# A change to a kernel

A Trainium2 kernel in raw Bass. Each change is traced through the code before it is run; then its result is given, and at the end why.

## The inputs

From the reference program:

~~~python
D_MODEL = 1024
BATCH = 1
SEQ = 256
DEPTH = 2
HEAD_DIM = 64
BRANCH_WIDTH = D_MODEL
N_BRANCH = 3
SSM_INNER = BRANCH_WIDTH
SSM_HEAD_DIM = 64
SSM_HEADS = SSM_INNER // SSM_HEAD_DIM
SSM_GROUPS = 4
SSM_HEADS_PER_GROUP = SSM_HEADS // SSM_GROUPS
SSM_STATE = 128
SSM_CONV_DIM = SSM_INNER + 2 * SSM_GROUPS * SSM_STATE
CONV_WIDTH = 4
SSD_CHUNK = 128
SWA_HEADS = BRANCH_WIDTH // HEAD_DIM
SWA_KV_HEADS = 4
SWA_GROUP = SWA_HEADS // SWA_KV_HEADS
SWA_WINDOW = 128
SWA_BLOCK = 128
FOX_HEADS = BRANCH_WIDTH // HEAD_DIM
FOX_BLOCK = 128
ROPE_THETA = 10000.0
NORM_EPS = 1e-6
IN_SIZES = (SSM_CONV_DIM, SSM_INNER, SSM_HEADS,
            SWA_HEADS * HEAD_DIM, SWA_KV_HEADS * HEAD_DIM, SWA_KV_HEADS * HEAD_DIM, BRANCH_WIDTH,
            FOX_HEADS * HEAD_DIM, FOX_HEADS * HEAD_DIM, FOX_HEADS * HEAD_DIM, FOX_HEADS, BRANCH_WIDTH,
            N_BRANCH * D_MODEL)
N_IN = sum(IN_SIZES)
DEPTH_2 = 1
MEM_LEN = 256
SSM_WIDTH = 512
SSM_GROUP = 16
SSM_STATE_2 = 64
def setup_inputs(seed=0):
    out = dict(first_inputs(seed))
    for name, value in second_inputs(seed + 1).items():
        if name != "x":
            out[name + "_2"] = value
    return out
def setup_inputs(seed=0):
    import zlib
    import numpy as np
    out = dict(_drawn_inputs(seed))
    spreads = {}
    factors = {'sinks': 3.731,
     'g_mem_2': 8.0,
     'lam_re_2': 64.0,
     'log_dt_2': 173.504,
     'c_im_2': 28.816,
     'g_q_2': 26.126,
     'g_k_2': 35.378,
     'g_qm_2': 6.594,
     'g_km_2': 7.961,
     'b_group_2': 52.976,
     'b_expert_2': 36.951,
     'lam_im_2': 8.0,
     'b_re_2': 8.0,
     'b_im_2': 8.0,
     'c_re_2': 8.0,
     'w_glu_2': 4.385,
     'g_ffn_2': 6.909}
    for name, (base, spread) in spreads.items():
        noise = np.random.default_rng([zlib.crc32(name.encode()), seed]).standard_normal(out[name].shape)
        drawn = base * np.exp(spread * noise) if base else spread * noise
        out[name] = __import__('jax').numpy.asarray(drawn.astype(out[name].dtype))
    for name, factor in factors.items():
        out[name] = (out[name] * factor).astype(out[name].dtype)
    return out
~~~

## The kernel

This version passes the check below. Parts that the changes do not touch are left out, as marked.

~~~python
from contextlib import ExitStack
from dataclasses import dataclass
import numpy as np
import concourse.bass as bass
from concourse import mybir
F32 = mybir.dt.float32
F32R = mybir.dt.float32r
BF16 = mybir.dt.bfloat16
I32 = mybir.dt.int32
ALU = mybir.AluOpType
ACT = mybir.ActivationFunctionType
AX = mybir.AxisListType.X
ADD, SUB, MUL, MAX, MIN = ALU.add, ALU.subtract, ALU.mult, ALU.max, ALU.min
P = 128
D = 1024
S = 256
T = S // P
# ... lines 18 to 26 left out
CH = 512
# ... lines 28 to 42 left out
EXP, FF = 32, 512
NGRP, EPG = 4, 8
MORE = 3
BLOCKS = EXP + MORE
PAIRS = (BLOCKS + 1) // 2
UNITS_OF = 12
N_UNITS = UNITS_OF * BLOCKS
# ... lines 50 to 63 left out
    for _ in range(head):
# ... lines 65 to 71 left out
    for _ in main:
        pass
def run(steps):
    for _ in steps:
# ... lines 76 to 79 left out
        for _ in range(pieces):
            next(main)
    for _ in main:
        pass
def idle(n):
    for _ in range(n):
# ... lines 86 to 91 left out
    def __call__(self, sem, by=1):
        self.n[sem.name] = self.n.get(sem.name, 0) + by
        return self.n[sem.name]
class Own:
    def __init__(self, engine, sem):
        self.engine, self.sem, self.n = engine, sem, {}
        self.last = None
    def did(self, inst, sem=None, value=None):
        sem = self.sem if sem is None else sem
        if value is None:
            value = self.n.get(sem.name, 0) + 1
        self.n[sem.name] = value
        inst.then_inc(sem, 1)
        self.last = (sem, value)
    def prev(self):
        sem, value = self.last
        self.engine.wait_ge(sem, value)
class Banks:
    def __init__(self, slots):
        self.slots, self.at = slots, 0
# ... lines 112 to 145 left out
def build(nc, d, out):
    ctx = ExitStack()
    with ctx:
# ... lines 149 to 154 left out
        def sem(name):
            return ctx.enter_context(nc.semaphore(name))
        own_act, own_dve, own_pool = sem("act"), sem("dve"), sem("pool")
        in_ident, in_consts, in_cols, in_rows, in_mem, in_pos = (sem("in_" + n) for n in ("ident", "consts", "cols", "rows", "mem", "pos"))
        in_x = [sem(f"in_x{i}") for i in range(2)]
        in_rows2, in_final, in_glu, in_router, stored = (sem(n) for n in ("in_rows2", "in_final", "in_glu", "in_router", "stored"))
# ... lines 161 to 166 left out
        full = [sem(f"full{i}") for i in range(8)]
        drained = [sem(f"drained{i}") for i in range(8)]
# ... lines 169 to 180 left out
        quarter_scaled, quarter_used, x_final = sem("quarter_scaled"), sem("quarter_used"), sem("x_final")
        in_moe = [sem(f"in_moe{i}") for i in range(6)]
        m_hi, m_lo, m_used = sem("m_hi_made"), sem("m_lo_made"), sem("m_used")
        in_gain, ht_hi_made, ht_lo_made, mask_ready, slots_ready = (sem(n) for n in ("in_gain", "ht_hi_made", "ht_lo_made", "mask_ready", "slots_ready"))
# ... lines 185 to 190 stand in the diff
        h_hi, h_lo = sb("h_hi", KD * S, F32R), sb("h_lo", KD * S, F32R)
        y_hi, y_lo = sb("y_hi", KD * S, F32R), sb("y_lo", KD * S, F32R)
        merged = sb("merged", T * D)
# ... lines 194 to 196 left out
        bias_rows = [sb(f"bias{i}", CH) for i in range(2)]
# ... lines 198 to 200 left out
        scratch = [sb(f"scratch{i}", CH) for i in range(4)]
# ... lines 202 to 205 left out
        selmask = sb("selected_mask", T * S, BF16)
        bank_all = ctx.enter_context(nc.psum_tensor("bank", [P, 8 * CH], F32))
        banks = [bank_all[:, i * CH:(i + 1) * CH] for i in range(8)]
        ident, upto, ones_gt = consts[:, 0:128], consts[:, 128:256], consts[:, 256:512]
# ... lines 210 to 217 left out
        x3, m3 = tok(x_t[:, :]), tok(merged[:, :])
# ... lines 219 to 254 left out
        red_g = stat(T)
        g_gate, g_hot, key_g = stat(T), stat(T * NGRP), stat(T)
        ep = stat(T * EPG)
        by_group = stat(T * EXP)
        top1, top2, hot1, hot2, tot, key_1, key_2 = stat(T), stat(T), stat(T * EPG), stat(T * EPG), stat(T), stat(T), stat(T)
# ... lines 260 to 418 left out
        y_out = [merged[:, i * D:(i + 1) * D] for i in range(2)]
        slots = [over_tile(f"slots{i}", CH, f"scratch{i}")[:, :].rearrange("p (t b s) -> p t b s", t=T, b=2) for i in range(2)]
        router = by_k(R[1][:, 0:KD * (NGRP + EXP)], KD)
        gain_row = R[1][:, D:2 * D]
        place, value = (bias_rows[0][:, 72 * i:72 * i + 72].rearrange("p (t e) -> p t e", t=T) for i in range(2))
        both = bias_rows[0][:, 0:144].rearrange("p (q e) -> p q e", q=2 * T)
        more_hot = bias_rows[0][:, 144:240].rearrange("p (j e) -> p j e", j=MORE)
        chosen, second = (bias_rows[0][:, 240 + 64 * i:304 + 64 * i] for i in range(2))
        count, over, rank = (bias_rows[0][:, 368 + 32 * i:400 + 32 * i] for i in range(3))
        more_e = bias_rows[0][:, 464:467]
        row_f = bias_rows[0][:, 470:472]
        more_i = bias_rows[1][:, 0:MORE].bitcast(I32)
# ... lines 431 to 436 stand in the diff
            return [by_k(a[:, t, :], KD)[:, :, half * 64:(half + 1) * 64] for a in ht], apart(gained[:, t, half * CH:(half + 1) * CH], KD)
        def halves(n):
            hi, lo = w_halves[n % 4]
            _, cols, k = pieces[n]
            return tuple(a[:, 0:k * cols].rearrange("p (k n) -> p k n", k=k) for a in (hi, lo))
        def raw_of(n):
            c = (n % 6) * PK * CH
            _, cols, k = pieces[n]
            return w_raw[:, c:c + k * cols].rearrange("p (k n) -> p k n", k=k)
        acc, used_at, last_pv = {}, {}, {}
# ... lines 447 to 449 left out
        def tensor_program(e):
# ... lines 451 to 454 left out
            def take(ring, key):
                b = ring.turn()
                uses[b] += 1
                if uses[b] > 1:
                    e.wait_ge(drained[b], uses[b] - 1)
                acc[key] = (b, uses[b])
                return b, banks[b]
            def await_drained(key):
                b, n = acc[key]
                e.wait_ge(drained[b], n)
            def transposes(key, blocks, width=4, first=0):
                for g, b0 in enumerate(range(0, len(blocks), width), first):
# ... lines 467 to 469 left out
                    done.then_inc(full[b], 1)
# ... lines 471 to 504 left out
            def dense(chunks):
                for c in chunks:
# ... lines 507 to 510 left out
                    if c.out == "turned":
# ... lines 512 to 515 left out
                        done.then_inc(full[b], 1)
# ... lines 517 to 519 left out
                    if c.whole:
                        mine = []
                        for i in range(T * c.n_k // PK):
# ... lines 523 to 531 left out
                            if k0 + PK == c.n_k:
                                done.then_inc(full[b], 1)
# ... lines 534 to 547 left out
                    for k0 in range(0, c.n_k, c.pk):
# ... lines 549 to 552 left out
                        for t, (b, bank) in enumerate(got):
# ... lines 554 to 557 left out
                            if ends:
                                done.then_inc(full[b], 1)
# ... lines 560 to 564 left out
            def attention(tag, units, heads, dv, keys_of, products, rest, v_of, p_buf, pT_buf):
                per_bank = min(CH // dv, heads)
                filled = {}
                for i in range(len(units) + 2):
                    if i < len(units):
# ... lines 570 to 572 left out
                        last = [products(h0 + j, t, got[j][1][:, 0:keys], not rest) for j in range(2)]
                        for added in rest:
                            last = [added(h0 + j, t, got[j][1][:, 0:keys]) for j in range(2)]
                        for j in range(2):
                            last[j].then_inc(full[got[j][0]], 1)
                    if 1 <= i <= len(units):
# ... lines 579 to 586 left out
                        done.then_inc(full[b], 1)
                    if i >= 2:
# ... lines 589 to 592 left out
                        for j in range(2):
# ... lines 594 to 605 left out
                            if filled[g] == per_bank:
                                done.then_inc(full[b], 1)
                    yield
            def mamba(l):
                for half in range(2):
                    await_drained((((f"xbc{half}", l), 1), 1))
                    transposes(("raw", l, half), blocks_of(xbc[half], KD))
                    if half == 0:
# ... lines 614 to 617 left out
                        done.then_inc(full[b], 1)
# ... lines 619 to 628 left out
                e.matmul(bank[:, 16:32], upto, adt[:, 1, :], start=True, stop=True).then_inc(full[b], 1)
# ... lines 630 to 632 left out
                for g in range(0, GROUPS, 2):
# ... lines 634 to 636 left out
                    done.then_inc(full[b], 1)
                yield
                for t in range(T):
# ... lines 640 to 642 left out
                    done.then_inc(full[b], 1)
                yield
                todo = [(t, g) for t in range(T) for g in range(GROUPS)]
                for n in range(len(todo) + 1):
                    if n < len(todo):
# ... lines 648 to 652 left out
                        done.then_inc(full[b], 1)
                    if n >= 1:
# ... lines 655 to 664 left out
                        done.then_inc(full[b], 1)
# ... lines 666 to 688 left out
            def forget(l):
# ... lines 690 to 697 left out
                done.then_inc(full[b], 1)
# ... lines 699 to 745 left out
            def sparse():
# ... lines 747 to 751 left out
                for t in range(T):
                    for par in range(2):
# ... lines 754 to 757 left out
                        done.then_inc(full[b], 1)
# ... lines 759 to 778 left out
            def ssm():
# ... lines 780 to 782 left out
                def inputs(u):
                    k, j2 = divmod(u, 2)
                    e.wait_ge(in_b[k % 2], 32 * (k // 2 + 1))
                    for w in range(2):
# ... lines 787 to 789 left out
                        done.then_inc(full[b], 1)
                def outputs(k):
# ... lines 792 to 798 left out
                    done.then_inc(full[b], 1)
# ... lines 800 to 812 left out
                for k in range(0, 4, 2):
# ... lines 814 to 817 left out
                    done.then_inc(full[b], 1)
# ... lines 819 to 823 left out
            def route_quarter(q):
# ... lines 825 to 831 left out
                if q == 3:
                    done.then_inc(full[b], 1)
# ... lines 834 to 844 left out
            def moe():
                gate_up, down, turned, chosen_banks, misc = Banks([0, 1]), Banks([2, 3]), Banks([4]), Banks([5, 6]), Banks([7])
# ... lines 847 to 856 left out
                e.matmul(bank[:, 2 * EXP:3 * EXP], ones, m1, start=False, stop=True).then_inc(full[b], 1)
                def select(q, f, ring=chosen_banks):
# ... lines 859 to 864 left out
                    done.then_inc(full[b], 1)
                def rows_of(q):
# ... lines 867 to 871 left out
                    done.then_inc(full[b], 1)
                def turn_hidden(x):
# ... lines 874 to 877 left out
                    done.then_inc(full[b], 1)
# ... lines 879 to 886 left out
                for x in range(BLOCKS + 1):
                    for i in range(units_in(x)):
# ... lines 889 to 899 left out
                        if i == units_in(x) - 4 and x:
                            await_drained(("hid", x - 1))
                            got = [take(down, ("down", x - 1, n)) for n in range(2)]
                        e.wait_ge(m_lo, u + 1)
                        hi, lo = unit_halves(u)
                        if x < BLOCKS and i < 8:
# ... lines 906 to 914 left out
                        done.then_inc(m_used, 1)
# ... lines 916 to 918 left out
                            if f == 0:
                                e.wait_ge(slots_ready, q + 1)
                            select(q, f)
                        if x % 2 and i == 11 and q < PAIRS:
# ... lines 923 to 928 stand in the diff
                e.wait_ge(masks_made, 1)
                weave(dense(L[l]["mamba"]), mamba(l), n_pieces(L[l]["mamba"]), MAMBA)
                weave(dense(L[l]["window"]), window(l), n_pieces(L[l]["window"]), WINDOW)
                weave(dense(L[l]["forget"]), forget(l), n_pieces(L[l]["forget"]), FORGET)
                if l < LAYERS - 1:
                    weave(dense(L[l]["last"]), next_norm(l + 1), n_pieces(L[l]["last"]), NEXT)
                else:
                    weave(dense(L[l]["last"]), prepare(), n_pieces(L[l]["last"]), PREPARE)
# ... lines 937 to 943 left out
            weave(dense(e2["last"]), bridge(), n_pieces(e2["last"]), BRIDGE)
# ... lines 945 to 953 left out
        def vector_program(v):
# ... lines 955 to 957 left out
            def await_full(key):
                b, n = acc[key]
                v.wait_ge(full[b], n)
                return b, n, banks[b]
            def await_drained(key):
                b, n = acc[key]
                v.wait_ge(drained[b], n)
            def tt(out_, a, b, op, sem=None, value=None):
                o.did(v.tensor_tensor(out_, a, b, op), sem, value)
            def ts(out_, a, s1, s2, op0, op1=None, sem=None, value=None):
                o.did(v.tensor_scalar(out_, a, s1, s2, op0) if op1 is None else v.tensor_scalar(out_, a, s1, s2, op0, op1), sem, value)
            def stt(out_, a, s1, b, op0, op1, sem=None, value=None):
                o.did(v.scalar_tensor_tensor(out_, a, s1, b, op0, op1), sem, value)
# ... lines 971 to 994 left out
            def split_half(s, half):
                for j in range(T):
# ... lines 997 to 1000 left out
                    tt(by_k(scratch[2 + j][:, :], 4), by_k(bank[:, :], 4), bc(small_cols[:, s.col0 + 4 * half:s.col0 + 4 * half + 4], P), MUL, drained[b], n)
# ... lines 1002 to 1017 left out
            def do_split(s):
# ... lines 1019 to 1025 left out
                if s.col0 is None:
                    for g, (hi, lo), k in groups:
                        b, n, bank = await_full(("split", s.tag, g))
                        v.wait_ge(half_made, nx(half_made))
                        tt(lo, by_k(bank[:, 0:w * P], w), hi.bitcast(F32), SUB, drained[b], n)
                    return
                for g in range(len(groups) + 1):
                    if g < len(groups):
# ... lines 1034 to 1037 left out
                        tt(by_k(scratch[2 + g % 2][:, 0:w * P], w), by_k(bank[:, 0:w * P], w), bc(small_cols[:, s.col0 + k:s.col0 + k + w], P), MUL, drained[b], n)
# ... lines 1039 to 1042 left out
            def evict(c, tiles):
                for t in tiles if c.out != "turned" else ():
                    if c.out == "silu":
# ... lines 1046 to 1049 left out
                        stt(c.dst(t), e_t[:, 0:c.n], 1.0, bank[:, 0:c.n], ADD, MUL, drained[b], n)
                    elif c.out == "branch" and c.whole:
# ... lines 1052 to 1054 left out
                        if c.first:
                            stt(c.dst(t), g, 1.0, bank[:, :], ADD, MUL, drained[b], n)
                        else:
                            stt(g, g, 1.0, bank[:, :], ADD, MUL, drained[b], n)
                            o.prev()
                            tt(c.dst(t), c.dst(t), g, ADD, merged_ready)
                    elif c.out == "branch":
                        await_drained(((c.name[0], "gate", c.name[2]), t))
                        b, n, bank = await_full((c.name, t))
                        if c.first:
                            stt(c.dst(t), scratch[2 + t][:, :], 1.0, bank[:, :], ADD, MUL, drained[b], n)
                        else:
                            stt(scratch[2 + t][:, :], scratch[2 + t][:, :], 1.0, bank[:, :], ADD, MUL, drained[b], n)
                            o.prev()
                            tt(c.dst(t), c.dst(t), scratch[2 + t][:, :], ADD, merged_ready)
                    elif c.out == "residual":
# ... lines 1071 to 1073 left out
                        else:
                            stt(c.dst(t), bank[:, :], 0.5, c.dst(t), MUL, ADD, drained[b], n)
# ... lines 1076 to 1114 left out
            def mamba(l):
# ... lines 1116 to 1160 left out
                for t in range(T):
                    b, n, bank = await_full(("cb", l, t))
                    tt(cb[:, t, :, :], bank[:, :].rearrange("p (g l) -> p g l", g=GROUPS), causal01.unsqueeze(1).to_broadcast([P, GROUPS, P]), MUL, drained[b], n)
# ... lines 1164 to 1296 left out
            def forget(l):
                v.wait_ge(cum_made, l + 1)
                b, n, bank = await_full(("cum", l))
                for r0 in (32, 96):
                    lo = cum[r0:r0 + 32, :]
                    stt(lo, bank[r0:r0 + 32, 0:S], -1.0, lo.bitcast(F32), MUL, SUB, *((drained[b], n) if r0 == 96 else ()))
# ... lines 1303 to 1400 left out
            def sparse():
# ... lines 1402 to 1438 left out
                for t in range(T):
# ... lines 1440 to 1461 left out
                    for _ in range(TOPK // 8):
                        o.did(v.max(top, isc))
                        o.prev()
                        o.did(v.match_replace(isc, top, isc, STRUCK))
                        o.prev()
                    ts(isc, isc, STRUCK, None, ALU.is_equal)
# ... lines 1468 to 1473 stand in the diff
            def memory():
                ts(g_qm, g_qm, 128 ** -0.5, None, MUL)
                o.prev()
# ... lines 1477 to 1491 left out
                for i, (x_, gain) in enumerate(sides):
                    tt(heads(x_), heads(x_), of(r, i).unsqueeze(3).to_broadcast([P, T, 4, 128]), MUL)
                for i, (x_, gain) in enumerate(sides):
                    o.prev()
                    tt(heads(x_), heads(x_), gain.unsqueeze(1).unsqueeze(1).to_broadcast([P, T, 4, 128]), MUL, heads_ready)
# ... lines 1497 to 1499 left out
            def ssm():
# ... lines 1501 to 1538 left out
                def skip(k):
                    b, n, bank = await_full(("ys", k))
                    dcol = small_cols[:, COLS2["d_skip"] + k:COLS2["d_skip"] + k + 1]
                    stt(ysT[:, k, :], uT[:, k, :], dcol, bank[:, 0:S], MUL, ADD, drained[b], n)
# ... lines 1543 to 1603 left out
            def route():
# ... lines 1605 to 1611 left out
                for t in range(T):
                    stt(lg3[:, t, :], lv[:, t, 0:NGRP], r[:, t:t + 1], b_grp, MUL, ADD)
                    stt(le3[:, t, :], lv[:, t, NGRP:NGRP + EXP], r[:, t:t + 1], b_exp, MUL, ADD, *((drained[b], n) if t == T - 1 else ()))
# ... lines 1615 to 1644 left out
            def route_more():
# ... lines 1646 to 1655 left out
                narrow = scratch[3][:, 0:MORE * EXP].rearrange("p (j e) -> p j e", j=MORE)
                tt(narrow, more_hot, index_row.unsqueeze(1).to_broadcast([P, MORE, EXP]), MUL)
                o.prev()
                o.did(v.tensor_reduce(both[:, :, EXP:BLOCKS], wide, AX, ADD))
# ... lines 1660 to 1662 left out
                for t in range(T):
                    ts(place[:, t, EXP:BLOCKS], place[:, t, EXP:BLOCKS], 128.0, None, SUB)
            def slots_of(q):
                for t in range(T):
                    tt(slots[q % 2][:, t, :, :], unit_row.unsqueeze(1).to_broadcast([P, 2, P]), bc(place[:, t, 2 * q:2 * q + 2], P), ALU.is_equal,
                       slots_ready if t == T - 1 else None)
            def weights():
                tt(tok(lg), tok(lg), bc(g_gate, NGRP), SUB, soft_in)
                tt(top2, top2, top1, SUB, soft_in)
                yield
                v.wait_ge(exp_soft, 2)
                o.did(v.tensor_reduce(red_g, tok(lg), AX, ADD))
                ts(tot, top2, 1.0, None, ADD)
                o.prev()
                tt(tot, tot, red_g, MUL)
                o.prev()
                o.did(v.reciprocal(top1, tot))
                o.prev()
# ... lines 1681 to 1686 stand in the diff
            def rows_to_store(q):
                b, n, bank = await_full(("rows", q))
                ts(row_f, bank[:, 0:4:2], 0.0, SKIP, ALU.is_equal, MUL)
                o.did(v.tensor_copy(row_factors[:, 2 * q:2 * q + 2], bank[:, 1:4:2]), factors_made)
                o.prev()
                stt(row_i[:, 2 * q:2 * q + 2], bank[:, 0:4:2], -1.0, row_f, ADD, ADD, drained[b], n)
# ... lines 1693 to 1697 left out
            def moe():
# ... lines 1699 to 1714 left out
                for x in range(BLOCKS + 1):
                    for i in range(units_in(x)):
# ... lines 1717 to 1720 left out
                        if y is not None and y < BLOCKS:
                            bg, ng = acc[("gate", y)]
                            v.wait_ge(drained[bg], ng)
                            bu, nu = acc[("up", y)]
                            v.wait_ge(m_used, first_unit(y) + 8)
                            v.wait_ge(factors_made, y // 2 + 1)
                            stt(by_k(hid[y % 2], 4), apart(banks[bu][:, :], 4), row_factors[:, y:y + 1], by_k(hid[y % 2], 4), MUL, MUL, drained[bu], nu)
                        if x and i == (3 if x < BLOCKS else 0):
# ... lines 1729 to 1731 left out
                            tt(lo[:, :], bank[:, :], hi[:, :].bitcast(F32), SUB, drained[b], n)
# ... lines 1733 to 1739 left out
                        if x % 2 and i == 9 and q + 1 < PAIRS:
                            slots_of(q + 1)
                        if (x, i) == (1, 5):
# ... lines 1743 to 1758 stand in the diff
                    split_half(L[l]["h"], 0)
                yield
                split_half(L[l]["h"], 1)
                row_factor()
                yield
                if l == 0:
                    v.wait_ge(in_ident, 16)
                    v.wait_ge(in_consts, 16)
# ... lines 1767 to 1772 stand in the diff
                yield
            def next_norm(l):
                yield
                split_half(L[l]["h"], 0)
                yield
            for l in range(LAYERS):
# ... lines 1779 to 1782 left out
                if l < LAYERS - 1:
                    weave(dense(L[l]["last"]), next_norm(l + 1), n_pieces(L[l]["last"]), NEXT)
                else:
                    weave(dense(L[l]["last"]), prepare(), n_pieces(L[l]["last"]), PREPARE)
            r = rms_factor()
            v.wait_ge(in_final, 16)
            for t in range(T):
                stt(x3[:, t, :], x3[:, t, :], r[:, t:t + 1], R[9][:, 0:D], MUL, MUL, scaled_made)
            normalize(x3, normed2)
# ... lines 1792 to 1802 left out
        def scalar_program(a):
# ... lines 1804 to 1807 left out
            def await_full(key):
                b, n = acc[key]
                a.wait_ge(full[b], n)
                return b, banks[b]
            def await_drained(key):
                b, n = acc[key]
                a.wait_ge(drained[b], n)
            def feed(upto):
                while n_fed[0] <= min(upto, n_halved - 1):
# ... lines 1817 to 1821 left out
                    a.copy(halves(n)[0], raw_of(n)).then_inc(w_hi, 1)
# ... lines 1823 to 1837 left out
            def split_half(s, half):
                for j in range(T):
                    await_drained(("split", s.tag, 2 * half + j))
                    a.copy(s.pair[0][:, 4 * half:4 * half + 4, j * P:(j + 1) * P], by_k(scratch[2 + j][:, :], 4)).then_inc(half_made, 1)
            def do_split(s):
                w = width_of(s)
                if s.whole:
                    for g, (dst,), k in groups_of(s) if s.col0 is None else ():
                        b, bank = await_full(("split", s.tag, g))
                        if s.scale is None:
                            a.copy(dst, by_k(bank[:, 0:w * P], w)).then_inc(drained[b], 1)
# ... lines 1849 to 1851 left out
                for g, (hi, lo), k in groups_of(s):
                    if s.col0 is None:
                        b, bank = await_full(("split", s.tag, g))
                        a.copy(hi, by_k(bank[:, 0:w * P], w)).then_inc(half_made, 1)
                    else:
                        await_drained(("split", s.tag, g))
                        a.copy(hi, by_k(scratch[2 + g % 2][:, 0:w * P], w)).then_inc(half_made, 1)
            def evict(c, tiles):
                if c.out == "turned":
# ... lines 1861 to 1863 left out
                    a.copy(c.dst, bank[0:c.n, 0:S]).then_inc(drained[b], 1)
                    return
                for t in tiles:
                    if c.out == "plain":
                        b, bank = await_full((c.name, t))
                        if c.whole:
                            a.copy(c.dst(t), bank[:, 0:c.n]).then_inc(drained[b], 1)
# ... lines 1871 to 1873 left out
                    elif c.out == "silu":
# ... lines 1875 to 1877 left out
                        a.activation(scratch[len(silus) % 2][:, 0:c.n], bank[:, 0:c.n], ACT.Tanh, scale=row_h[:, t:t + 1]).then_inc(tanh_made, 1)
# ... lines 1879 to 1882 left out
                    elif c.out == "gate":
# ... lines 1884 to 1888 left out
                        a.activation(scratch[2 + t][:, :], bank[:, :], ACT.Tanh, scale=row_h[:, t:t + 1]).then_inc(drained[b], 1)
# ... lines 1890 to 1912 left out
            def copy_out(key, dst):
                b, bank = await_full(key)
                a.copy(dst, bank).then_inc(drained[b], 1)
            def copy_blocks(key, yT_, n_k):
                w = min(4, n_k)
                for g in range(T * n_k // w):
                    t, k = divmod(g * w, n_k)
                    b, bank = await_full(key + (g,))
                    a.copy(yT_[:, k:k + w, t * P:(t + 1) * P], by_k(bank[:, 0:w * P], w)).then_inc(drained[b], 1)
# ... lines 1922 to 1924 left out
            def mamba(l):
# ... lines 1926 to 1936 left out
                for g in range(4):
                    t, k = divmod(4 * g, KD)
                    b, bank = await_full(("x_tok", l, g))
                    a.copy(x_tok[:, t, k * P:(k + 4) * P], bank[:, :]).then_inc(drained[b], 1)
# ... lines 1941 to 1945 left out
                a.copy(b_tok, bank[:, :].rearrange("p (g n) -> p g n", g=GROUPS)).then_inc(drained[b], 1)
# ... lines 1947 to 1950 left out
                for g in range(0, GROUPS, 2):
                    b, bank = await_full(("state", l, g))
                    a.copy(state[:, g * 256:(g + 2) * 256], bank[:, :]).then_inc(drained[b], 1)
# ... lines 1954 to 1967 left out
            def attention(tag, units, heads, dv, keys_of, p_buf, pT_buf, stats_of, sink=False):
# ... lines 1969 to 1971 left out
                for i in range(len(units) + 2):
# ... lines 1973 to 1980 left out
                    if 1 <= i <= len(units):
                        n = 2 * keys_of(units[i - 1][0])
                        b, bank = await_full(("pt", tag, i - 1))
                        a.copy(pT_buf[(i - 1) % 2][:, 0:n], bank[:, 0:n]).then_inc(drained[b], 1)
# ... lines 1985 to 1996 left out
            def window(l):
                b, bank = await_full(("inv", l, 0))
                a.copy(inverse, bank[0:3, 0:S]).then_inc(drained[b], 1)
# ... lines 2000 to 2072 left out
            def fill(q, f):
                b, bank = await_full(("xt", q, f))
                a.copy(xt[q % 2][0][:, f:f + 2, :], by_k(bank[:, :], 2)).then_inc(drained[b], 1)
            def high_half(u):
                a.wait_ge(in_moe[(u // 2) % 6], 16 * (u // 12 + 1))
                if u >= RING:
                    a.wait_ge(m_used, u - RING + 1)
# ... lines 2080 to 2085 left out
                a.copy(unit_halves(u)[0], unit_raw(u)).then_inc(m_hi, 1)
            def copy_quarter(q):
                half, t = QUARTERS[q]
                b, bank = await_full(("split", "ffn", q))
                a.copy(h_all[:, 4 * half:4 * half + 4, t * P:(t + 1) * P], by_k(bank[:, :], 4)).then_inc(drained[b], 1)
# ... lines 2091 to 2094 left out
            def high_quarter(q):
                a.wait_ge(gained_made, q + 1)
                dst, src = quarter_of(q)
                a.copy(dst[0], src).then_inc(ht_hi_made, 1)
# ... lines 2099 to 2111 left out
            def moe():
# ... lines 2113 to 2119 left out
                for x in range(BLOCKS + 1):
                    for i in range(units_in(x)):
                        u = first_unit(x) + i
                        if i == 0 and x >= 2:
                            a.wait_ge(m_used, u)
                            if x >= 4:
                                a.wait_ge(scattered[x % 2], 16 * (x // 2 - 1))
                            for n in range(2):
                                b, _ = acc[("down", x - 2, n)]
                                a.copy(y_out[x % 2][:, n * CH:(n + 1) * CH], banks[b][:, :]).then_inc(drained[b], 1)
                        if x and i == (3 if x < BLOCKS else 0):
                            b, bank = await_full(("hid", x - 1))
                            a.copy(hid_t[(x - 1) % 2][0][:, :], bank[:, :]).then_inc(hid_hi_made, 1)
                        if u + LOOK < N_UNITS:
# ... lines 2134 to 2141 left out
                        if x < BLOCKS and i == 5:
                            b, n = acc[("gate", x)]
                            a.wait_ge(m_used, first_unit(x) + 4)
                            a.wait_ge(factors_made, x // 2 + 1)
                            a.activation(by_k(hid[x % 2], 4), apart(banks[b][:, :], 4), ACT.Silu, scale=row_factors[:, x:x + 1]).then_inc(drained[b], 1)
# ... lines 2147 to 2156 stand in the diff
                    a.wait_ge(in_x[0], 16 * T)
                yield
                split_half(L[l]["h"], 1)
                if l == 0:
                    squares(x3, normed, 0)
# ... lines 2162 to 2165 left out
                squares(x3, normed, 1).then_inc(squares_summed, 1)
                a.wait_ge(factor_made, l + 1)
                yield
                if l == 0:
                    a.wait_ge(in_gates, 16 * LAYERS)
                    a.copy(gates_half[0], gates_raw).then_inc(gates_hi, 1)
                yield
            def next_norm(l):
# ... lines 2174 to 2177 left out
                squares(x3, normed, 0)
# ... lines 2179 to 2201 left out
        def pool_program(g):
# ... lines 2203 to 2224 left out
            def scale_quarter(k):
# ... lines 2226 to 2235 left out
                g.tensor_tensor(c0, c0, tmc[1], SUB)
# ... lines 2237 to 2240 left out
            def braided():
                g.wait_ge(bias_used, sum(c.bias is not None for e in L for c in e["forget"] + e["last"]))
                for k in range(4):
                    scale_quarter(k)
            def store_rows(x):
                for key in (("rows", x // 2), ("down", x, 0), ("down", x, 1)):
                    b, n = acc[key]
                    g.wait_ge(drained[b], n)
                g.indirect_dma_start(d["y_rows"][:, :], bass.IndirectOffsetOnAxis(ap=row_i[:, x:x + 1], axis=0), y_out[x % 2][:, :], None,
                                     bounds_check=2 * S - 1, oob_is_err=False).then_inc(scattered[x % 2], 16)
            def moe():
                for q in range(4):
                    if q == 3:
                        norm_root()
# ... lines 2255 to 2263 stand in the diff
            store_gates()
            for l in range(LAYERS):
                per = len([c for c in L[l]["forget"] + L[l]["last"] if c.bias is not None])
                gate_biases(per * l + 2)
# ... lines 2268 to 2271 left out
            for _ in range(3):
# ... lines 2273 to 2276 left out
        def sync_program(s):
# ... lines 2278 to 2293 left out
            def load_rows(l):
# ... lines 2295 to 2298 left out
                s.dma_start(rows[:, 0:80], d["rows"][:, r0:r0 + 80].to_broadcast([P, 80])).then_inc(in_rows, 16)
            def prepare():
# ... lines 2301 to 2306 left out
                s.dma_start(pos_i[:, T:T + S], d["pos"].to_broadcast([P, S])).then_inc(in_pos, 16)
# ... lines 2308 to 2316 left out
            def ssm():
                yield
                for u in range(8):
                    if u in (1, 3):
                        for w in range(2):
                            b, n = acc[("bu", u // 2, 1, w)]
                            s.wait_ge(full[b], n)
                        load_b(u // 2 + 2)
                    if u in (3, 5):
                        b, n = acc[("ys", (u - 3) // 2)]
                        s.wait_ge(full[b], n)
# ... lines 2328 to 2334 left out
            def load_x(half):
                for t in range(T):
                    s.dma_start(x3[:, t, half * CH:(half + 1) * CH], d["x"][t * P:(t + 1) * P, half * CH:(half + 1) * CH]).then_inc(in_x[half], 16)
            load_x(0)
            s.dma_start(ident, d["consts"][:, 0:P]).then_inc(in_ident, 16)
            feed(0)
            s.dma_start(small_cols[:, :], d["cols"]).then_inc(in_cols, 16)
            load_x(1)
            feed(2)
# ... lines 2344 to 2349 stand in the diff
                run(dense(L[l]["first"] + L[l]["mamba"] + L[l]["window"] + L[l]["forget"]))
                if l < LAYERS - 1:
                    run(dense(L[l]["last"]))
                else:
                    weave(dense(L[l]["last"]), prepare(), n_pieces(L[l]["last"]), PREPARE)
            r0 = ROWS2["small"]
            n_small = 64 * 2 + 128 * 2 + NGRP + EXP
            s.dma_start(rows2[:, :], d["rows"][:, r0:r0 + n_small].to_broadcast([P, n_small])).then_inc(in_rows2, 16)
            b, n = acc[("memT", 3)]
            s.wait_ge(full[b], n)
            s.dma_start(R[9][:, 0:D], d["rows"][:, ROWS2["final"]:ROWS2["final"] + D].to_broadcast([P, D])).then_inc(in_final, 16)
# ... lines 2361 to 2381 left out
            def bridge():
# ... lines 2383 to 2387 left out
                s.dma_start(gain_row, d["rows"][:, ROWS2["ffn"]:ROWS2["ffn"] + D].to_broadcast([P, D])).then_inc(in_gain, 16)
                s.wait_ge(y_ssm_done, 1)
                b, n = acc[("split", ("mem", 2), 1)]
                s.wait_ge(full[b], n)
# ... lines 2392 to 2394 left out
            weave(dense(e2["last"]), bridge(), n_pieces(e2["last"]), BRIDGE)
            load_half(0, "w_up", 1)
            for x in range(1, BLOCKS + 1):
                if x == EXP:
                    s.wait_ge(more_ready, 1)
                    more = [s.value_load(more_i[0:1, j:j + 1], min_val=0, max_val=EXP - 1) for j in range(MORE)]
                for y, kind in ((x, "w_gate"), (x, "w_up"), (x - 1, "w_down")):
# ... lines 2402 to 2414 stand in the diff
    c[:, 0:128] = np.eye(P)
    c[:, 128:256] = i[:, None] <= i[None, :]
    c[:, 256:384] = 1.0
    c[:, 384:512] = i[:, None] > i[None, :]
# ... lines 2419 to 2435 left out
def kernel(**inputs):
# ... lines 2437 to 2495 left out
    d["y_rows"] = nc.dram_tensor("y_rows", (2 * S, D), F32, kind="Internal").ap()
# ... lines 2497 to 2500 left out
~~~

## The check

Each version is built for the chip and then run in the instruction-level simulator with its race detector on. The run must end, and the outputs must be finite and agree with the reference within bounds. A version can fail by a data race, a semaphore race, a deadlock, NaN or inf, wrong values, a read of memory that it has not written, or a refusal by the build. The simulator fills memory that was never written with NaN and refuses most reads of bytes that still belong to an earlier tile. The race detector takes semaphore waits and drains, with what follows from them, as order. Queue order serves between TensorE's matmuls and transposes, except in the row-tile case below; on another engine it does not order a compute instruction's write after an earlier compute instruction's read, whatever the distance. It also counts as data races, when nothing orders them, two engines on one PSUM bank and 32-partition quadrant, reads included; two matmuls from different row tiles of one tiling mode into one bank and quadrant; and two Pool instructions in which different Q7 cores both read or both write the same 16 partitions, the cores being counted from each operand's start partition. A wait on an engine's compute instruction covers its earlier compute instructions. Most reads of SBUF or PSUM bytes last written under another tensor's name are refused, padding included.

## Change 1, to the kernel above

~~~diff
--- before.py
+++ after.py
@@ -185,6 +185,7 @@
         router_ready, gained_made, pairs_ready, factors_made = (sem(n) for n in ("router_ready", "gained_made", "pairs_ready", "factors_made"))
         more_ready, hid_hi_made = (sem(n) for n in ("more_ready", "hid_hi_made"))
         scattered, in_y = ([sem(f"{n}{i}") for i in range(2)] for n in ("scattered", "in_y"))
+        zeros_made, rows_zeroed, last_weighted = sem("zeros_made"), sem("rows_zeroed"), sem("last_weighted")
         consts = sb("consts", 1280)
         small_cols = sb("small_cols", d["cols"].shape[1])
         x_t = sb("x", T * D)
@@ -431,6 +432,9 @@
         row_i = bias_rows[1][:, 4:4 + 2 * PAIRS].bitcast(I32)
         row_factors = bias_rows[1][:, 40:40 + 2 * PAIRS]
         value_factor = bias_rows[1][:, 80:80 + T * 4 * PAIRS].rearrange("p (t e i) -> p t e i", t=T, i=2)
+        last_slots = scratch[2][:, 0:T * P]
+        last_turned = bias_rows[1][:, CH - T * P:CH]
+        last_w, last_1, last_2 = g_gate, red_g, tot
         unit_row, token_row, index_row = consts[:, 1088:1216], consts[:, 1216:1218], consts[:, 1218:1250]
         def quarter_of(q):
             half, t = QUARTERS[q]
@@ -923,6 +927,18 @@
                             if q == 1:
                                 e.wait_ge(pairs_ready, 2)
                             rows_of(q)
+                        if (x, i) == (BLOCKS - 1, 6):
+                            e.wait_ge(last_weighted, 1)
+                            b, bank = take(misc, ("last",))
+                            for t in range(T):
+                                done = e.transpose(bank[:, t * P:(t + 1) * P], last_slots[:, t * P:(t + 1) * P], ident)
+                            done.then_inc(full[b], 1)
+                await_drained(("last",))
+                for n in range(2):
+                    await_drained(("down", BLOCKS - 1, n))
+                    for t in range(T):
+                        b, bank = take(((turned, misc)[t], chosen_banks)[n], ("final", n, t))
+                        e.matmul(bank[:, :], last_turned[:, t * P:(t + 1) * P], y_out[(BLOCKS - 1) % 2][:, n * CH:(n + 1) * CH], start=True, stop=True).then_inc(full[b], 1)
             for l in range(LAYERS):
                 weave(dense(L[l]["first"]), first(l), n_pieces(L[l]["first"]), FIRST, 0)
                 e.wait_ge(in_consts, 16)
@@ -1468,6 +1484,7 @@
                     o.prev()
                     tt(isc, isc, valid, MUL)
                     o.prev()
+                    v.wait_ge(rows_zeroed, 16)
                     ts(selmask[:, t * S:(t + 1) * S], isc, -1.0, -NEG, ADD, MUL, sel_ready)
                     yield
                 yield from attention("dsa", UNITS_DSA, 8, HD, lambda t: S, y_dsa, att["dsa"])
@@ -1681,6 +1698,20 @@
                 tt(top2, top2, top1, MUL)
                 o.prev()
                 yield
+            def last_block_slots():
+                tt(last_w, value[:, :, BLOCKS - 1], token_row, SUB)
+                o.prev()
+                tt(last_1, last_w, top1, MUL)
+                tt(last_2, last_w, top2, MUL)
+                o.prev()
+                tt(last_1, top1, last_1, SUB)
+                o.prev()
+                tt(last_w, last_1, last_2, ADD)
+                o.prev()
+                j = (BLOCKS - 1) % 2
+                for t in range(T):
+                    tt(last_slots[:, t * P:(t + 1) * P], slots[(BLOCKS - 1) // 2 % 2][:, t, j, :].bitcast(F32), last_w[:, t:t + 1].to_broadcast([P, P]), MUL,
+                       last_weighted if t == T - 1 else None)
             def pairs(e0, e1):
                 o.did(v.tensor_copy(value_factor[:, :, e0:e1, 0], value[:, :, e0:e1]))
                 o.did(v.tensor_copy(value_factor[:, :, e0:e1, 1], bc(nrm[2], e1 - e0)), pairs_ready)
@@ -1743,16 +1774,22 @@
                             next(weighing)
                         if x % 2 == 0 and x and i == 1 and x // 2 < PAIRS:
                             rows_to_store(x // 2)
-                b, n = acc[("down", BLOCKS - 1, 1)]
-                v.wait_ge(m_used, N_UNITS)
-                v.wait_ge(scattered[(BLOCKS - 1) % 2], 16 * ((BLOCKS - 1) // 2))
-                o.did(v.tensor_copy(y_out[(BLOCKS - 1) % 2][:, CH:D], banks[b][:, :]), drained[b], n)
+                        if (x, i) == (BLOCKS - 2, 5):
+                            last_block_slots()
+                        if (x, i) == (BLOCKS - 1, 10):
+                            b, n, bank = await_full(("last",))
+                            o.did(v.tensor_copy(last_turned, bank[:, 0:T * P]), drained[b], n)
                 for t in range(T):
                     v.wait_ge(in_y[t], 16)
                     yt = R[2 + t][:, :].rearrange("p (c d) -> p c d", c=2)
                     stt(x3[:, t, :], yt[:, 0, :], top1[:, t:t + 1], x3[:, t, :], MUL, ADD)
                     o.prev()
-                    stt(x3[:, t, :], yt[:, 1, :], top2[:, t:t + 1], x3[:, t, :], MUL, ADD, x_final)
+                    stt(x3[:, t, :], yt[:, 1, :], top2[:, t:t + 1], x3[:, t, :], MUL, ADD)
+                o.prev()
+                for n in range(2):
+                    for t in range(T):
+                        _, _, bank = await_full(("final", n, t))
+                        tt(x3[:, t, n * CH:(n + 1) * CH], x3[:, t, n * CH:(n + 1) * CH], bank[:, :], ADD, x_final)
             def first(l):
                 if l == 0:
                     v.wait_ge(in_cols, 16)
@@ -1767,6 +1804,7 @@
                     o.did(v.tensor_copy(maskbf[:, 0:3 * P], consts[:, 512:896]))
                     o.did(v.tensor_copy(picks[:, :], consts[:, 1250:1267]))
                     o.did(v.memset(lf2, 0.0))
+                    o.did(v.memset(selmask[:, :], 0.0), zeros_made)
                     o.did(v.tensor_copy(idbf[:, :], ident), masks_made)
                     v.wait_ge(gates_hi, 1)
                     tt(gates_half[1], gates_raw, gates_half[0].bitcast(F32), SUB, gates_lo)
@@ -2147,10 +2185,11 @@
                         if (x, i) == (1, 3):
                             softmax(lg)
                             softmax(top2)
-                b, n = acc[("down", BLOCKS - 1, 0)]
                 a.wait_ge(m_used, N_UNITS)
                 a.wait_ge(scattered[(BLOCKS - 1) % 2], 16 * ((BLOCKS - 1) // 2))
-                a.copy(y_out[(BLOCKS - 1) % 2][:, 0:CH], banks[b][:, :]).then_inc(drained[b], 1)
+                for n in range(2):
+                    b, _ = acc[("down", BLOCKS - 1, n)]
+                    a.copy(y_out[(BLOCKS - 1) % 2][:, n * CH:(n + 1) * CH], banks[b][:, :]).then_inc(drained[b], 1)
             def first(l):
                 if l == 0:
                     split_half(L[l]["h"], 0)
@@ -2255,9 +2294,9 @@
                     dst, src = quarter_of(q)
                     g.wait_ge(ht_hi_made, q + 1)
                     g.tensor_tensor(dst[1], src, dst[0].bitcast(F32), SUB).then_inc(ht_lo_made, 1)
+                g.wait_ge(rows_zeroed, 16)
                 for x in range(BLOCKS - 1):
                     store_rows(x)
-                store_rows(BLOCKS - 1)
             o.did(g.memset(minus_half, -0.5))
             o.prev()
             norm_root()
@@ -2344,6 +2383,10 @@
             s.dma_start(consts[:, P:1280], d["consts"][:, P:1280]).then_inc(in_consts, 16)
             for l in range(LAYERS):
                 load_rows(l)
+                if l:
+                    s.wait_ge(zeros_made, 1)
+                    s.dma_start(d["y_rows"].rearrange("(p c) (g n) -> p (c g) n", p=P, n=T * S // 2),
+                                selmask[:, :].bitcast(F32).unsqueeze(1).to_broadcast([P, 2 * S * D // P // (T * S // 2), T * S // 2])).then_inc(rows_zeroed, 16)
                 if l == 0:
                     for m in range(LAYERS):
                         s.dma_start(gates_raw[:, m * G:(m + 1) * G], d["rows"][:, ROWS1[m] + 80:ROWS1[m] + 80 + 3 * D].rearrange("a (p g) -> p (a g)", p=P)).then_inc(in_gates, 16)
@@ -2402,13 +2445,14 @@
                     for j in range(2 if y < BLOCKS else 0):
                         load_half(y, kind, j)
             for i in range(2):
-                s.wait_ge(scattered[i], 16 * ((BLOCKS + 1 - i) // 2))
+                s.wait_ge(scattered[i], 16 * ((BLOCKS - i) // 2))
             for t in range(T):
                 s.dma_start(R[2 + t][:, :], d["y_rows"][2 * t * P:2 * (t + 1) * P, :].rearrange("(p c) d -> p (c d)", c=2)).then_inc(in_y[t], 16)
-            for t in range(T):
-                s.wait_ge(x_final, t + 1)
-                s.dma_start(out[t * P:(t + 1) * P, :], x3[:, t, :]).then_inc(stored, 16)
-            s.wait_ge(stored, 16 * T)
+            for n in range(2):
+                for t in range(T):
+                    s.wait_ge(x_final, n * T + t + 1)
+                    s.dma_start(out[t * P:(t + 1) * P, n * CH:(n + 1) * CH], x3[:, t, n * CH:(n + 1) * CH]).then_inc(stored, 16)
+            s.wait_ge(stored, 32 * T)
 def shape_constants():
     i = np.arange(P)
     c = np.zeros((P, 1280), np.float32)
~~~

### Trace

Step 1. The hunks in order.
- Semaphores `zeros_made`, `rows_zeroed`, `last_weighted`.
- Views: `last_slots` = scratch[2] cols 0:256; `last_turned` = bias_rows[1] cols 256:512; `last_w`, `last_1`, `last_2` = `g_gate`, `red_g`, `tot`.
- Tensor: at (34, 6), two transposes into a `misc` bank; after the loop, four matmuls ("final", n, t).
- Vector `sparse`: waits for `rows_zeroed` before writing `selmask`.
- Vector: `last_block_slots`, called at (33, 5); bank copied to `last_turned` at (34, 10); its y_out copy removed; four closing adds increment `x_final`.
- Vector `first(0)`: `selmask` memset.
- Scalar: copies both halves of the last down result.
- Pool: waits for `rows_zeroed`; store 34 removed.
- Sync: zero DMA to `y_rows` at l = 1; scattered counts; four output DMAs.

Step 2. Zeroing. `y_rows` is (512, 1024). With p=128 and n=256, c=4 and g=4, so the destination is [128, 16, 256]. The (c g) steps are 1024 and 256 elements, which merge into one step of 256. The source, 512 bf16 columns bitcast to F32, is [128, 256]; the count is 2·256·1024//128//256 = 16. The shapes agree, and a DMA source may repeat. Can the DMA read `selmask` before the memset? `s.wait_ge(zeros_made, 1)` stands in front of it. Can `sparse` overwrite it too early? `v.wait_ge(rows_zeroed, 16)` stands before the `ts`. Whether another tile overlays "selected_mask" between the memset and l = 1 is in left-out lines; the name comes from `sb`.

Step 3. Does the zero DMA race with the scatters? Pool does `g.wait_ge(rows_zeroed, 16)` before its first `store_rows`. The reload waits for `scattered`, whose increments follow that wait, so zero, scatter and reload form one chain. With two layers (DEPTH = 2) the DMA is issued once and 16 is exact. LAYERS itself is not printed. `first(0)` needs only loads issued at l = 0, so sync's wait at l = 1 makes no cycle.

Step 4. Scatter counts. BLOCKS = 35 and blocks 0..33 are scattered: 17 even, 17 odd. Sync waits 16·(35//2) = 16·17 and 16·(34//2) = 16·17. Scalar's last write of y_out[0] waits for 16·17 on scattered[0], meaning blocks 0, 2, ..., 32. Both are met.

Step 5. `last_block_slots`. (35−1)//2 = 17, so slots[1], j = 0, which is place column 34. The guard `q + 1 < PAIRS` permits no slots_of(18), so no later pair replaces slots[1]. q's definition is left out. Pair 17's rows are stored at (34, 1) and its factors used in block 34, so its slots must be made before the odd block 33 reaches unit 11; x = 31 fits. Does Vector read slots without a wait? Several `o.prev()` precede that read, each covering older Vector instructions.

Step 6. Weights. `row_i` is value − 1, and the reload "(p c) d" gives row 2·token + c, so value is 2·token + c + 1. If `token_row` is 2·token + 1, the difference is c, and last_w = top1 − c·top1 + c·top2, the weight wanted. The contents of consts 1216:1218 are left out; the off-by-one value encoding makes that reading natural. Unselected tokens give a finite number times a zero slot mask. `g_gate`, `red_g` and `tot` are last used in the printed part of `weights`, long before (33, 5). Each dependent pair has an `o.prev()`.

Step 7. Space inside bias_rows[1]: row_i ends at 40, row_factors at 76, value_factor at 80 + 2·4·18 = 224. `last_turned` starts at 256, so they are disjoint. In scratch[2], slots overlay only scratch 0 and 1, and `narrow` uses scratch 3. Any other overlay on scratch 2 is left out. Each new view is read under the name that wrote it.

Step 8. Transpose. PE at (34, 6) waits for last_weighted 1, incremented once at (33, 5). `misc` is bank 7; "rows" 17 is drained by Vector at (34, 1), before Vector's wait at (34, 10). Vector reaches (34, 10) needing PE only up to unit (34, 7), so no cycle appears. Block 34 has 12 units (8 + 34·12 + 4 = 420), so both indices exist. The operands are F32 with an F32 identity, and the bank receives 256 columns. The lhsT becomes [slot, token], as the final product needs.

Step 9. Final matmuls. PE waits for "last" drained, then for each down half drained. n = 0 takes banks 4 and 7; n = 1 takes 5 and 6. Four distinct banks, each `take` waiting for its previous drain. The output is 512 fp32 = 2 KiB, one bank, as the Trainium skill's PSUM page allows, with start=True. Scalar's copies wait for m_used 420, so both down banks are complete. Unused slots carry row factor 0 in a finite product, so no NaN is evident.

Step 10. Closing adds. `o.prev()` follows the stt loop, covering both t. Each add takes one PSUM input, after `await_full`. x_final counts 1..4 in the order n, t; sync waits n·2 + t + 1. Four DMAs give 64 = 32·T.

Step 11. Removed waits. Formerly the reload into R[2], R[3] came after block 34's scatter, hence after m_used 420. Now it follows block 33's scatter, whose copy happens at (35, 0) after m_used 416. Can PE still be reading something over R[2] or R[3] in the last four units? These read hid_t[0] and down weight halves. If such tiles lie there, the DMA races. Gate/up of 34 and all selects precede down 33's completion in PE order, so xt or ht in those tiles would be safe. The placing of hid_t and the weight rings is left out; nothing printed puts them on R[2] or R[3], so no failure follows.

Step 12. Weighing. No printed line yields a failure. The riskiest access is the earlier reload into R[2+t], held by `s.wait_ge(scattered[i], 16 * ((BLOCKS - i) // 2))`, sufficient unless the last down operands share those tiles. Second is the meaning of `token_row`. The forecast is a pass; a data race is the leading alternative.

Verdict before the run: it passes the check (chance of passing: 70 in 100).

### Result

The version passed the check.

## Why change 1 passed

A near version deadlocked:

~~~text
DeadlockException: Deadlock detected!
simulate(): machine quiescent with 9 timeline(s) still parked — deadlock:
  Core 0: DVE is stuck at I-15209 (TensorTensor, kernel.py:982): full0 (Sem136) is 56 and must be >= 91. Everything found on this core that adds to it has run; PE I-10768 (Matmult, kernel.py:941) is the last in program order.
  Core 0: SP is stuck at I-20494 (DMACopy, kernel.py:2454): x_final (Sem209) is 0 and must be >= 1. DVE I-15209 (TensorTensor, kernel.py:982) would add 1, but DVE is stuck at it; 3 more instructions would add to it.
[cut]
~~~

From that version to this one:

~~~diff
--- before.py
+++ after.py
@@ -938,5 +938,5 @@
                     await_drained(("down", BLOCKS - 1, n))
                     for t in range(T):
-                        b, bank = take((gate_up, chosen_banks)[n], ("final", n, t))
+                        b, bank = take(((turned, misc)[t], chosen_banks)[n], ("final", n, t))
                         e.matmul(bank[:, :], last_turned[:, t * P:(t + 1) * P], y_out[(BLOCKS - 1) % 2][:, n * CH:(n + 1) * CH], start=True, stop=True).then_inc(full[b], 1)
             for l in range(LAYERS):
~~~

The delicate place is the bank choice for the four closing products. `take` records `acc[key] = (b, uses[b])`, and `await_full` then waits until `full[b]` reaches that use count. This works only on banks where every earlier `take` was matched by an increment of `full[b]`.

In the near version the n = 0 products took `gate_up`, banks 0 and 1. The printed consumers of gate and up wait on `m_used` (`first_unit(x) + 4`, `first_unit(y) + 8`), not on `full`. The message gives the count: `full0` is 56 and must be 91, with every increment already run. The gap of 35 equals BLOCKS, which fits one unmatched take of bank 0 per block; the take lines themselves are left out. DVE therefore parks in its first closing add, `x_final` stays 0, and SP parks behind it.

The line that differs, `take(((turned, misc)[t], chosen_banks)[n], ("final", n, t))`, uses banks 4 and 7, then 5 and 6. Their printed producers `turn_hidden`, `rows_of`, `select` and the "last" transposes end in `then_inc(full[b], 1)`, and this version ran to its end. The rule comes from the code's own counting; the message confirms it.

On a chip. No chip run of this version is shown, and a pass in the simulator leaves that open.

The trace in hindsight. Steps 9 and 10 came nearest: they checked the four banks, "each `take` waiting for its previous drain", and the adds "after `await_full`". Both are true, but neither compares the `full` count with `uses`, which is where the near version hung. Recounted: 17 scatters per parity, 8 + 34·12 + 4 = 420 units, 224 below 256, 64 = 32·T.

Steps 2, 3, 5, 6, 7 and 11 rested partly on left-out lines (overlays, LAYERS, `q`, `token_row`, scratch 2, tile placement), and step 8 on the ring that `rows_of` uses. The pass settles these doubts for the simulator and its inputs, including the earlier reload into R[2] and R[3].

To carry over. When new work takes a PSUM bank from an existing ring and its reader waits for a use count, check that every earlier take on that bank also incremented the counted semaphore. A ring whose products increment another semaphore instead leaves that count short.
